# A change to a kernel

A Trainium2 kernel in Tile. Each change is traced through the code before it is run; then its result is given, and at the end why.

## The inputs

From the reference program:

~~~python
D_MODEL = 1024
BATCH = 1
SEQ = 512
DEPTH = 1
GRID_W = 64
CTX_LEN = 256
RET_HEADS = 4
RET_QK_DIM = 256
RET_V_DIM = 512
RET_CHUNK = 128
CONV_DIM = D_MODEL
CONV_WIDTH = 31
D_FF = 2816
ROPE_BASE = 10000.0
EPS = 1e-6
N_MOD = 9
RET_QK_W = RET_HEADS * RET_QK_DIM
RET_V_W = RET_HEADS * RET_V_DIM
K0 = RET_QK_W
V0 = 2 * RET_QK_W
G0 = V0 + RET_V_W
C0 = G0 + RET_V_W
GA0 = C0 + 2 * CONV_DIM
GB0 = GA0 + D_MODEL
IN_WIDTH = GB0 + D_MODEL
IN_SPLITS = (K0, V0, G0, C0, GA0, GB0)
kernel_name = 'hybrid_retention_conformer_dit'
F32 = jnp.float32
_first_inputs = setup_inputs
_narrow_inputs = setup_inputs
~~~

The reference program's inputs, by name, type and shape:

~~~text
x: float32 [1, 512, 1024]
c: float32 [1, 1024]
ctx: float32 [1, 256, 1024]
c_ctx: float32 [1024]
w_mod: float32 [1, 1024, 9216]
b_mod: float32 [1, 9216]
norm_ffn1: float32 [1, 1024]
w_ffn1_in: float32 [1, 1024, 5632]
w_ffn1_out: float32 [1, 2816, 1024]
norm_mix: float32 [1, 1024]
w_in: float32 [1, 1024, 10240]
ret_decay_f: float32 [1, 4]
ret_decay_b: float32 [1, 4]
ret_gn_w: float32 [1, 2048]
w_ret_out: float32 [1, 2048, 1024]
conv_w: float32 [1, 31, 1024]
conv_b: float32 [1, 1024]
conv_ln_w: float32 [1, 1024]
conv_ln_b: float32 [1, 1024]
w_conv_out: float32 [1, 1024, 1024]
w_out: float32 [1, 1024, 1024]
norm_ffn2: float32 [1, 1024]
w_ffn2_in: float32 [1, 1024, 5632]
w_ffn2_out: float32 [1, 2816, 1024]
final_norm: float32 [1024]
~~~

## The kernel

This version passes the check below.

~~~python
from contextlib import ExitStack
import numpy as np
import concourse.bass as bass
import concourse.tile as tile
from concourse import mybir
from concourse.masks import make_identity
from concourse._compat import with_exitstack
F32 = mybir.dt.float32
F32R = mybir.dt.float32r
BF16 = mybir.dt.bfloat16
AF = mybir.ActivationFunctionType
ALU = mybir.AluOpType
P = 128
D = 1024
KT = D // P
L = 512
LC = 256
DFF = 2816
NJ = DFF // P
GROUPS = ((0, 8), (8, 7), (15, 7))
GROUPS1 = ((0, 4), (4, 4), (8, 4), (12, 3), (15, 3), (18, 4))
STEPS_IN = (0, 2, 2, 6, 6, 8)
STEPS_OUT = (8, 6, 6, 6, 6, 0)
LA = L + LC
H = LA // 2
NH = 4
DV = 512
CW = 31
PAD = CW // 2
GRID_W = 64
EPS = 1e-6
ROPE_BASE = 10000.0
V_N1, V_NM, V_N2, V_FN, V_CB, V_LW, V_LB, V_GN, V_CW, V_BM = 0, 8, 16, 24, 32, 40, 48, 56, 72, 72 + 248
V_ALL = V_BM + 72
SX = 896
HALVES = (slice(0, 256), slice(256, 512))
SC = 640
CONV_AT = ((0, 1, 2), (3, 4), (5, 6), (7,))
MOD_STEPS = (
    [(2, b) for b in range(8)]
    + [(i, b) for b in range(8) for i in (3, 4)]
    + [(5, b) for b in range(8)]
    + [(i, b) for b in range(8) for i in (6, 7)]
    + [(8, b) for b in range(8)]
)
HOME = {"hx": "right1", "th": "left1", "tl": "left1", "wy": "left1", "sg": "left1", "wm": "left1"}
HOME.update({t: "left2" for t in ("gx", "gc", "y", "sx", "sc")})
HOME.update({t: "right2" for t in ("h", "o")})
@with_exitstack
def hybrid_layer_kernel(ctx: ExitStack, tc: tile.TileContext, a: dict, out: bass.AP):
    nc = tc.nc
    cp = ctx.enter_context(tc.tile_pool(name="cp", bufs=1))
    sp = ctx.enter_context(tc.tile_pool(name="sp", bufs=1))
    pp = ctx.enter_context(tc.tile_pool(name="pp", bufs=8, space=bass.MemoryType.PSUM))
    dp = ctx.enter_context(tc.tile_pool(name="dp", bufs=1, space=bass.MemoryType.DRAM))
    count = [0]
    pools = {}
    def open_pool(key, side):
        pools[key] = tc.alloc_tile_pool(name=key, bufs=1, side=side, reuse_waits="tile")
    def t_(shape, dt, tag, bufs=1):
        count[0] += 1
        pool = pools[HOME[tag.rstrip("0123456789")]] if tag.rstrip("0123456789") in HOME else sp
        return pool.tile(list(shape), dt, tag=tag, name=f"{tag}_{count[0]}", bufs=bufs)
    def tmp(shape=(P, 512), dt=F32):
        return t_(shape, dt, "t", 6)
    def ps(shape=(P, 512)):
        count[0] += 1
        return pp.tile(list(shape), F32, tag="ps", name=f"ps_{count[0]}")
    def f32(ap):
        return ap.bitcast(F32)
    def raw_tile(shape):
        return t_(shape, F32, "wraw", 4)
    def unit(src, n=1024):
        raw = raw_tile((P, n))
        nc.sync.dma_start(raw, src)
        hi = t_((P, n), F32R, "wh", 4)
        nc.scalar.copy(hi, raw)
        lo = t_((P, n), F32R, "wl", 4)
        nc.vector.tensor_sub(lo, raw, f32(hi))
        return hi, lo
    def units(src, n=1024):
        return [unit(src[:, i * n:(i + 1) * n], n) for i in range(2)]
    def mm3(o, w, x, first, last):
        nc.tensor.matmul(o, w[0], x[0], start=first, stop=False)
        nc.tensor.matmul(o, w[0], x[1], start=False, stop=False)
        nc.tensor.matmul(o, w[1], x[0], start=False, stop=last)
    def col(w, k, c=P):
        return w[0][:, k * c:(k + 1) * c], w[1][:, k * c:(k + 1) * c]
    def proj(o, w, xs, ks=None, c=slice(None)):
        n = len(xs)
        for k in range(n) if ks is None else ks:
            mm3(o, col(w, k), (xs[k][0][:, c], xs[k][1][:, c]), k == 0, k == n - 1)
    cs = cp.tile([P, KT, 2], F32, name="cs")
    nc.sync.dma_start(cs, a["ccT"])
    open_pool("right1", "right")
    open_pool("left1", "left")
    hx = [t_((P, LA), F32, f"hx{b}") for b in range(KT)]
    xs, cx = slice(0, L), slice(L, LA)
    vec = cp.tile([P, V_ALL], F32, name="vec")
    nc.gpsimd.dma_start(vec, a["vecs"])
    ccrow = [t_((P, D), F32, tag) for tag in ("kh", "kl")]
    crow = [raw_tile((P, D)) for _ in range(2)]
    for v in range(2):
        nc.vector.memset(crow[v], 0.0)
        nc.sync.dma_start(crow[v][0:1, :], a["cc"][:, v * D:(v + 1) * D])
    rope = cp.tile([P, 144], F32, name="rope")
    ident = cp.tile([P, P], F32, name="ident")
    make_identity(nc, ident)
    ident_h = cp.tile([P, P], F32, name="ident_h")
    nc.vector.tensor_scalar_mul(ident_h, ident, -0.5)
    ones = cp.tile([P, P], F32, name="ones")
    nc.vector.memset(ones, 1.0)
    epsb = cp.tile([P, 1], F32, name="epsb")
    nc.vector.memset(epsb, EPS)
    nc.scalar.activation(cs, cs, AF.Silu)
    first = tmp((P, P))
    nc.gpsimd.memset(first, 0.0)
    nc.gpsimd.memset(first[0:1, :], 1.0)
    ccps = []
    for v in range(2):
        nc.scalar.activation(crow[v][0:1, :], crow[v][0:1, :], AF.Silu)
        for i in range(2):
            pb, c = ps(), slice(512 * i, 512 * i + 512)
            nc.tensor.matmul(pb, first, crow[v][:, c], start=True, stop=True)
            ccps.append((ccrow[v][:, c], pb))
    mx = cp.tile([P, 72], F32, name="mx")
    mc = cp.tile([P, 40], F32, name="mc")
    dots = cp.tile([P, KT, 2, 2], F32, name="dots")
    rtags = [f"{t}{i}" for i in range(8) for t in ("th", "tl")]
    def first_mods(b):
        raw = [[t_((P, 512), F32, rtags[(4 * b + 2 * i + n) % 16]) for n in range(2)] for i in range(2)]
        for i in range(2):
            for n in range(2):
                nc.sync.dma_start(raw[i][n], a["w_mod0"][2 * b + i, :, n * 512:(n + 1) * 512])
        pm = ps()
        for k in range(KT):
            nc.tensor.matmul(pm[0:2, 0:P], cs[:, k, :], raw[0][k // 4][:, k % 4 * P:(k % 4 + 1) * P],
                             start=k == 0, stop=k == KT - 1)
        row = tmp()
        nc.vector.tensor_copy(row[0:2, 0:P], pm[0:2, 0:P])
        nc.tensor.transpose(pm[:, P:P + 2], row[0:2, 0:P], ident[0:2, 0:2])
        for n in range(2):
            c = slice(n * 512, (n + 1) * 512)
            nc.vector.scalar_tensor_tensor(tmp((P, 512), BF16), raw[1][n], 1.0, ccrow[0][:, c], ALU.mult, ALU.mult,
                                           accum_out=dots[:, b, 0, n:n + 1])
            m = tmp()
            nc.gpsimd.tensor_mul(m, raw[1][n], ccrow[1][:, c])
            nc.scalar.activation(m, m, AF.Copy, accum_out=dots[:, b, 1, n:n + 1])
        nc.vector.tensor_scalar(ab1[:, 0, b, :], pm[:, P:P + 2], bm1[:, 8 + b:9 + b], vec[:, V_N1 + b:V_N1 + b + 1],
                                ALU.add, ALU.mult)
        shift(slice(b, b + 1), 0)
    def shift(bs, v):
        t = ab1[:, 1, bs, v]
        nc.vector.tensor_add(t, dots[:, bs, v, 0], dots[:, bs, v, 1])
        nc.vector.tensor_add(t, t, vec[:, V_BM + bs.start:V_BM + bs.stop])
    def mods(n):
        i, b = MOD_STEPS[n]
        raw = t_((P, D), F32, "wm", 2)
        nc.gpsimd.dma_start(raw, a["w_mod"][n])
        j = 8 * i + b
        for v, dst in ((0, mx), (1, mc)):
            if v == 1 and i > 4:
                continue
            junk = tmp((P, D), BF16)
            nc.vector.scalar_tensor_tensor(
                junk, raw, 1.0, ccrow[v], ALU.mult, ALU.mult, accum_out=dst[:, j:j + 1])
    ab1 = cp.tile([P, 2, 8, 2], F32, name="ab1")
    deriv = {"x1": ab1[:, :, :, 0], "c1": ab1[:, :, :, 1]}
    def scale_shift(key, src, sc, sh, nrm, b, n=1):
        if key not in deriv:
            deriv[key] = cp.tile([P, 2, 8], F32, name=f"ab_{key}")
        t = deriv[key][:, :, b:b + n]
        j = 8 * sc + b
        nc.vector.tensor_add(t[:, 0, :], src[:, j:j + n], bm1[:, j:j + n])
        nc.vector.tensor_mul(t[:, 0, :], t[:, 0, :], vec[:, nrm + b:nrm + b + n])
        j = 8 * sh + b
        nc.vector.tensor_add(t[:, 1, :], src[:, j:j + n], vec[:, V_BM + j:V_BM + j + n])
    gnh = cp.tile([P, 16], F32, name="gnh")
    nc.vector.tensor_scalar_mul(gnh, vec[:, V_GN:V_GN + 16], -0.5)
    bm1 = cp.tile([P, 72], F32, name="bm1")
    nc.vector.tensor_scalar_add(bm1, vec[:, V_BM:V_BM + 72], 1.0)
    def gate_vec(key, src, i, half):
        t = cp.tile([P, 8], F32, name=f"g_{key}")
        nc.vector.tensor_add(t, src[:, 8 * i:8 * i + 8], vec[:, V_BM + 8 * i:V_BM + 8 * i + 8])
        if half:
            nc.vector.tensor_scalar_mul(t, t, 0.5)
        return t
    def square_sum(acc, src, b):
        if b == 0:
            nc.scalar.activation(acc, src, AF.Square)
            return None
        sq = tmp()[:, :src.shape[-1]]
        if b == KT - 1:
            nc.vector.tensor_mul(sq, src, src)
            return sq
        nc.scalar.activation(sq, src, AF.Square)
        nc.vector.tensor_add(acc, acc, sq)
    def rstd_sum(acc, sq, c):
        n = c.stop - c.start
        nt = n // P
        pv = ps()
        for i in range(nt):
            o = pv[:, 2 * i:2 * i + 2]
            nc.tensor.matmul(o, acc[:, c.start + i * P:c.start + (i + 1) * P], ones[:, 0:2], start=True, stop=False)
            nc.tensor.matmul(o, sq[:, i * P:(i + 1) * P], ones[:, 0:2], start=False, stop=True)
        v = tmp((P, 2, 4))
        y = v[:, 1, :nt]
        rsqrt(y, v[:, 0, :nt], pv[:, 0:2 * nt:2], 1.0 / D)
        dg = tmp()
        for i in range(nt):
            nc.vector.tensor_scalar_mul(dg[:, i * P:(i + 1) * P], ident_h, y[:, i:i + 1])
        return dg[:, :n]
    def rstd_bcast(dg):
        pr = ps()
        n = dg.shape[-1]
        nc.tensor.matmul(pr[:, :n], ones, dg, start=True, stop=True)
        return pr[:, :n]
    def preload_sqrt():
        nc.scalar.activation(tmp((P, 1)), epsb, AF.Sqrt)
    def rsqrt(y, var, src, scale):
        n = y.shape[-1]
        w = tmp((P, 8))
        root, w = w[:, 0:n], w[:, 4:4 + n]
        nc.scalar.activation(root, src, AF.Sqrt, scale=scale, bias=epsb)
        nc.vector.tensor_scalar(var, src, scale, EPS, ALU.mult, ALU.add)
        nc.vector.reciprocal(root, root)
        for i in range(n):
            c = slice(i, i + 1)
            nc.vector.scalar_tensor_tensor(w[:, c], root[:, c], var[:, c], root[:, c], ALU.mult, ALU.mult)
        nc.vector.scalar_tensor_tensor(y, w, -3.0, root, ALU.add, ALU.mult)
    def norm_mod(src, pr, t, b, hi, lo):
        v = tmp()[:, :src.shape[-1]]
        sh = t[:, 1, b:b + 1]
        nc.vector.scalar_tensor_tensor(v, src, t[:, 0, b:b + 1], pr, ALU.mult, ALU.mult)
        nc.scalar.activation(hi, v, AF.Identity, bias=sh)
        nc.vector.scalar_tensor_tensor(lo, v, sh, f32(hi), ALU.add, ALU.subtract)
    def norm_mods(src, pr, t, dst, c, blocks=range(KT)):
        for b in blocks:
            norm_mod(src[b][:, c], pr, t, b, dst[b][0][:, c], dst[b][1][:, c])
    def split(hi, lo, src):
        nc.scalar.copy(hi, src)
        nc.vector.tensor_sub(lo, src, f32(hi))
    def u_tiles():
        return [(t_((P, LA), F32R, f"uh{b}"), t_((P, LA), F32R, f"ul{b}")) for b in range(KT)]
    def part(us, c):
        return [(hi[:, c], lo[:, c]) for hi, lo in us]
    def ffn(w_in, w_out, u, tags, evac, head, tail):
        g = []
        def gated(j, pa, pb):
            s = tmp()
            nc.scalar.activation(s, pa, AF.Silu)
            nc.vector.tensor_mul(s, s, pb)
            hi, lo = t_((P, L), F32R, tags[2 * j]), t_((P, L), F32R, tags[2 * j + 1])
            split(hi, lo, s)
            g.append((hi, lo))
        for k0, nk in GROUPS:
            del g[:]
            j0 = 0
            if k0 == 0:
                for pw in head():
                    gated(j0, *pw)
                    j0 += 1
            for j in range(j0, nk):
                wa, wb = units(w_in[k0 + j])
                pa, pb = ps(), ps()
                proj(pa, wa, u)
                proj(pb, wb, u)
                gated(j, pa, pb)
            last = k0 + nk == NJ
            src = lambda mm: w_out[mm, :, 2 * k0 * P:2 * (k0 + nk) * P]
            for mm in range(2 if last else 4):
                w = units(src(mm), nk * P)
                for i in range(2):
                    px = ps()
                    proj(px, w[i], g)
                    evac(2 * mm + i, px, slice(0, L), last)
        w = units(src(2), nk * P) + units(src(3), nk * P)
        px = [ps() for _ in range(4)]
        for n, c in enumerate(HALVES):
            for i in range(4):
                proj(px[i][:, c], w[i], g, c=c)
                evac(4 + i, px[i][:, c], c, True)
                tail(4 * n + i)
    def weights(src, n=None):
        n = n or src.shape[-1]
        hi, lo = t_((P, n), F32R, "wh", 4), t_((P, n), F32R, "wl", 4)
        nc.scalar.copy(hi, src)
        nc.vector.tensor_sub(lo, src, f32(hi))
        return hi, lo
    def operands(kb):
        b1, b2 = hx[kb], hx[kb + 4]
        b11, b12, b21, b22 = b1[:, :H], b1[:, H:], b2[:, :H], b2[:, H:]
        ta, tb = t_((P, 2, H), F32, "sg", 4), t_((P, 2, H), F32, "sg", 4)
        nc.vector.tensor_sub(ta[:, 0, :], b11, b12)
        nc.vector.tensor_sub(ta[:, 1, :], b12, b22)
        nc.vector.tensor_sub(tb[:, 0, :], ta[:, 1, :], b11)
        nc.vector.tensor_add(tb[:, 1, :], b21, tb[:, 0, :])
        out = []
        for i, t in enumerate((ta, tb)):
            hi, lo = t_((P, 2, H), F32R, f"th{2 * kb + i}"), t_((P, 2, H), F32R, f"tl{2 * kb + i}")
            split(hi, lo, t)
            out += [(hi[:, n, :], lo[:, n, :]) for n in range(2)]
        return out
    def chunk(j, u, t, keep):
        r0, r1 = raw_tile((P, D)), raw_tile((P, D))
        nc.sync.dma_start(r0, a["w1i"][j, :, :D])
        nc.sync.dma_start(r1, a["w1i"][j, :, D:])
        q = D // 2
        a11, a12, a21, a22 = r0[:, :q], r0[:, q:], r1[:, :q], r1[:, q:]
        y = t_((P, q), F32, "wy")
        w0 = weights(r0)
        nc.vector.tensor_add(y, a21, a22)
        nc.vector.tensor_add(a21, a21, a11)
        w1 = weights(r1)
        w2 = weights(y)
        nc.vector.tensor_add(a11, y, a11)
        nc.vector.tensor_add(a12, a11, a12)
        w3 = weights(r0)
        lo_, hi_ = slice(0, H), slice(H, LA)
        pa, pb, pc, pd = (ps()[:, :H] for _ in range(4))
        def product(o, w, half, x, first):
            for k in range(4):
                ws = slice(half * q + k * P, half * q + (k + 1) * P)
                for n, (i, m) in enumerate(((0, 0), (0, 1), (1, 0))):
                    nc.tensor.matmul(o, w[i][:, ws], x[k][m], start=first and k == n == 0, stop=k == 3 and n == 2,
                                     skip_group_check=True)
        p1, p7 = tmp()[:, :H], tmp()[:, :H]
        s, c = t_((P, LA), F32, "sg", 4), t_((P, LA), F32, "sg", 4)
        product(pa, w0, 0, part(u[:4], lo_), True)
        nc.scalar.copy(p1, pa)
        product(pd, w1, 0, [x[1] for x in t], True)
        nc.scalar.copy(p7, pd)
        product(pa, w0, 1, part(u[4:], lo_), False)
        nc.scalar.activation(s[:, lo_], pa, AF.Silu)
        product(pd, w1, 1, [x[3] for x in t], False)
        product(pc, w2, 0, [x[0] for x in t], True)
        nc.vector.tensor_sub(p7, p7, pc)
        product(pb, w3, 0, [x[2] for x in t], True)
        nc.vector.tensor_add(p1, p1, pb)
        product(pc, w3, 1, part(u[4:], hi_), False)
        nc.vector.tensor_sub(c[:, lo_], pd, p1)
        nc.vector.tensor_sub(c[:, hi_], p7, p1)
        if not keep:
            nc.vector.tensor_add(s[:, hi_], p1, pc)
            nc.scalar.activation(s[:, hi_], s[:, hi_], AF.Silu)
            nc.vector.tensor_mul(s, s, c)
            return s
        nc.vector.tensor_mul(s[:, lo_], s[:, lo_], c[:, lo_])
        keep(s, lo_)
        nc.vector.tensor_add(s[:, hi_], p1, pc)
        nc.scalar.activation(s[:, hi_], s[:, hi_], AF.Silu)
        nc.vector.tensor_mul(s[:, hi_], s[:, hi_], c[:, hi_])
        keep(s, hi_)
    def ffn1(u):
        g = []
        def keep(j, s):
            hi, lo = t_((P, LA), F32R, f"hx{2 * j}"), t_((P, LA), F32R, f"hx{2 * j + 1}")
            split(hi, lo, s)
            g.append((hi, lo))
        def plain(pa, pb, pc):
            s = t_((P, LA), F32, "sg", 4)
            nc.scalar.activation(s[:, xs], pa, AF.Silu)
            nc.vector.tensor_mul(s[:, xs], s[:, xs], pb)
            nc.scalar.activation(s[:, cx], pc[:, 0, :], AF.Silu)
            nc.vector.tensor_mul(s[:, cx], s[:, cx], pc[:, 1, :])
            return s
        ux, uc = part(u, xs), part(u, cx)
        todo_g = [plain(*p) for p in start(ux, uc)]
        t = [operands(kb) for kb in range(4)]
        for j, s in enumerate(todo_g):
            keep(j, s)
        off = 0
        for gi, (k0, nk) in enumerate(GROUPS1):
            for j in range(2 if k0 == 0 else 0, nk):
                if k0 and j == nk - 1:
                    g.append((t_((P, LA), F32R, f"hx{2 * j}"), t_((P, LA), F32R, f"hx{2 * j + 1}")))
                    chunk(k0 + j, u, t, lambda s, c: split(g[-1][0][:, c], g[-1][1][:, c], s[:, c]))
                elif k0:
                    keep(j, chunk(k0 + j, u, t, None))
                if k0:
                    mod_step(STEPS_IN[gi] * (j + 1) // nk - STEPS_IN[gi] * j // nk)
                    continue
                wa, wb = units(a["w1i"][j])
                pa, pb, pc = ps(), ps(), ps((P, 2, LC))
                proj(pa, wa, ux)
                proj(pb, wb, ux)
                proj(pc[:, 0, :], wa, uc)
                proj(pc[:, 1, :], wb, uc)
                keep(j, plain(pa, pb, pc))
            n = 2 * nk * P
            last = k0 + nk == NJ
            gx_, gc_ = part(g, xs), part(g, cx)
            if last:
                h, hc = open_h()
            def out_units(mm):
                hi, lo = unit(a["w1o"][mm, :, off:off + n], n)
                return [(hi[:, i * n // 2:(i + 1) * n // 2], lo[:, i * n // 2:(i + 1) * n // 2]) for i in range(2)]
            for mm in () if last else range(4):
                mod_step(STEPS_OUT[gi] * (mm + 1) // 4 - STEPS_OUT[gi] * mm // 4)
                w = out_units(mm)
                px, pc = [ps() for _ in range(2)], [ps() for _ in range(2)]
                for ks in (range(nk - 1), (nk - 1,)) if mm == 0 else (range(nk),):
                    for i in range(2):
                        proj(px[i], w[i], gx_, ks)
                        proj(pc[i][:, :LC], w[i], gc_, ks)
                for i in range(2):
                    part_sum(2 * mm + i, px[i], pc[i][:, :LC])
            if last:
                w = [x for mm in range(4) for x in out_units(mm)]
                pc = [ps()[:, :LC] for _ in range(6)]
                for ks in (range(nk - 1), (nk - 1,)):
                    for i in range(6):
                        proj(pc[i], w[i], gc_, ks)
                        if ks[-1] == nk - 1:
                            evac1c(hc, i, pc[i])
                for i in (6, 7):
                    pc = ps()[:, :LC]
                    proj(pc, w[i], gc_)
                    evac1c(hc, i, pc)
                for i in range(4):
                    px = ps()
                    proj(px, w[i], gx_)
                    evac1(h, i, px, xs)
                    tail1(i - 4, h, hc)
                px = [ps() for _ in range(4)]
                for m, c in enumerate(HALVES):
                    for i in range(4):
                        proj(px[i][:, c], w[4 + i], gx_, c=c)
                        evac1(h, 4 + i, px[i][:, c], c)
                        tail1(4 * m + i, h, hc)
            off += n
            del g[:]
        return h
    whole, wholec = slice(0, L), slice(0, LC)
    def norm_start(b, c, pr, t, hi, lo):
        src = hx[b][:, c]
        v = tmp()[:, :src.shape[-1]]
        sh = t[:, 1, b:b + 1]
        nc.vector.scalar_tensor_tensor(v, src, t[:, 0, b:b + 1], pr, ALU.mult, ALU.mult)
        nc.scalar.activation(hi, v, AF.Identity, bias=sh)
        nc.vector.scalar_tensor_tensor(lo, v, sh, f32(hi), ALU.add, ALU.subtract)
        nc.scalar.activation(src, v, AF.Identity, bias=sh)
    def start(u, uc):
        for b in range(KT):
            nc.sync.dma_start(hx[b][:, xs], a["xT"][:, b, :])
        sq = [square_sum(acc, hx[b][:, xs], b) for b in range(KT)][-1]
        for o, pb in ccps:
            nc.scalar.copy(o, pb)
        w, px = [], [ps() for _ in range(4)]
        r1 = r1c = None
        done = [0, 0]
        def products(n, k1):
            for k in range(done[n], k1):
                for i in (2 * n, 2 * n + 1):
                    proj(px[i], w[i], u, (k,))
            done[n] = k1
        dg = rstd_sum(acc, sq, whole)
        for b in range(KT):
            first_mods(b)
            if b == 0:
                r1 = rstd_bcast(dg)
                w += units(a["w1i"][0])
            norm_start(b, xs, r1, deriv["x1"], *u[b])
            if b == 3:
                w += units(a["w1i"][1])
            if b == 5:
                for i in range(KT):
                    nc.sync.dma_start(hx[i][:, cx], a["ctxT"][:, i, :])
            if b >= 1:
                products(0, b - 1)
            if b >= 4:
                products(1, b - 2)
        sqc = [square_sum(accc, hx[j][:, cx], j) for j in range(KT)][-1]
        products(0, 7)
        dgc = rstd_sum(accc, sqc, wholec)
        products(1, 7)
        shift(slice(0, KT), 1)
        r1c = rstd_bcast(dgc)
        for b in range(KT):
            norm_start(b, cx, r1c, deriv["c1"], *uc[b])
        products(0, KT)
        products(1, KT)
        pc = [ps((P, 2, LC)) for _ in range(2)]
        for i in range(4):
            proj(pc[i // 2][:, i % 2, :], w[i], uc)
        nc.gpsimd.dma_start(rope, a["rope"])
        nc.gpsimd.dma_start(hdram[:, :, xs], a["xT"])
        nc.gpsimd.dma_start(hdram[:, :, cx], a["ctxT"])
        return [(px[0], px[1], pc[0]), (px[2], px[3], pc[1])]
    todo = list(range(len(MOD_STEPS)))
    hg = {key: cp.tile([P, 8], F32, name=f"g_{key}") for key in ("x1", "c1")}
    def mod_step(count):
        for _ in range(count):
            if todo:
                n = todo.pop(0)
                mods(n)
                if n < 8:
                    for key, src in (("x1", mx), ("c1", mc)):
                        nc.vector.tensor_scalar(hg[key][:, n:n + 1], src[:, 16 + n:17 + n],
                                                vec[:, V_BM + 16 + n:V_BM + 17 + n], 0.5, ALU.add, ALU.mult)
                if n == 23:
                    scale_shift("x2", mx, 4, 3, V_NM, 0, 8)
                    scale_shift("c2", mc, 4, 3, V_NM, 0, 8)
                if n == 31:
                    hg["x2"] = gate_vec("x2", mx, 5, False)
                if n == 47:
                    scale_shift("x3", mx, 7, 6, V_N2, 0, 8)
                if n == 55:
                    hg["x3"] = gate_vec("x3", mx, 8, True)
    def residual(dst, p, g, b):
        nc.vector.scalar_tensor_tensor(dst, p, g[:, b:b + 1], dst, ALU.mult, ALU.add)
    acc = t_((P, L), F32, "acc")
    accc = t_((P, LC), F32, "accc")
    hdram = dp.tile([P, KT, LA], F32, name="hdram")
    def part_sum(b, px, pc):
        r = t_((P, LA), F32, "sg", 4)
        nc.scalar.activation(r[:, xs], px, AF.Identity, scale=hg["x1"][:, b:b + 1])
        nc.scalar.activation(r[:, cx], pc, AF.Identity, scale=hg["c1"][:, b:b + 1])
        nc.gpsimd.dma_start(hdram[:, b, :], r, accum_op=ALU.add)
    def open_h():
        pools.pop("left1").release()
        open_pool("left2", "left")
        h = [t_((P, L), F32, f"gx{b}") for b in range(KT)]
        hc2 = [t_((P, 2, LC), F32, f"gc{i}") for i in range(4)]
        for i in range(4):
            nc.gpsimd.dma_start(hc2[i], hdram[:, 2 * i:2 * i + 2, cx])
        for b in range(KT):
            nc.gpsimd.dma_start(h[b], hdram[:, b, xs])
        return h, [hc2[b // 2][:, b % 2, :] for b in range(KT)]
    def evac1(h, b, p, c):
        residual(h[b][:, c], p, hg["x1"], b)
        st["sq", c.start] = square_sum(acc[:, c], h[b][:, c], b)
        nc.gpsimd.dma_start(hdram[:, b, c], h[b][:, c])
    def evac1c(hc, b, p):
        residual(hc[b], p, hg["c1"], b)
        st["sqc"] = square_sum(accc, hc[b], b)
    st = {}
    def tail1(n, h, hc):
        if n == -4:
            preload_sqrt()
            st["c"] = rstd_sum(accc, st["sqc"], wholec)
        if n == -3:
            st["rc"] = rstd_bcast(st["c"])
            u = u_tiles()
            st["u"], st["uc"] = part(u, xs), part(u, cx)
        if -3 <= n <= 0:
            norm_mods(hc, st["rc"], deriv["c2"], st["uc"], wholec, range(2 * n + 6, 2 * n + 8))
        if n == 4:
            st["a"] = rstd_sum(acc, st["sq", 0], HALVES[0])
        if n == 6:
            st["ra"] = rstd_bcast(st["a"])
        if n == 7:
            norm_mods(h, st["ra"], deriv["x2"], st["u"], HALVES[0], range(4))
    h = ffn1(u_tiles())
    pools.pop("right1").release()
    open_pool("right2", "right")
    lg = cp.tile([P, 8], F32, name="lg")
    s_ = cp.tile([P, 4, 8], F32, name="lg_s")
    dec = t_((P, 8), F32, "kl")
    nc.gpsimd.dma_start(dec, a["dec"].broadcast_to([P, 8]))
    az, e, sr, s2 = (s_[:, i, :] for i in range(4))
    nc.scalar.activation(az, dec, AF.Abs)
    nc.scalar.activation(e, az, AF.Exp, scale=-1.0)
    nc.vector.tensor_scalar_add(az, e, 2.0)
    nc.vector.reciprocal(az, az)
    nc.vector.tensor_mul(sr, e, az)
    nc.vector.tensor_mul(s2, sr, sr)
    nc.vector.tensor_scalar_mul(e, s2, 1.0 / 15)
    for k in (13, 11, 9, 7, 5, 3):
        nc.vector.scalar_tensor_tensor(e, e, 1.0 / k, s2, ALU.add, ALU.mult)
    nc.vector.scalar_tensor_tensor(e, e, 1.0, sr, ALU.add, ALU.mult)
    nc.vector.tensor_scalar_min(az, dec, 0.0)
    nc.vector.scalar_tensor_tensor(lg, e, -2.0, az, ALU.mult, ALU.add)
    uc, u = st["uc"], st["u"]
    def head2(n):
        if n == 0:
            st["b"] = rstd_sum(acc, st["sq", 256], HALVES[1])
            norm_mods(h, st["ra"], deriv["x2"], u, HALVES[0], range(4, KT))
        if n == 2:
            norm_mods(h, rstd_bcast(st["b"]), deriv["x2"], u, HALVES[1])
    ypart = dp.tile([P, KT, NH, L], F32, name="ypart")
    conv = []
    def conv_chunk(j):
        wa, wg = units(a["w_cv"][j])
        pa, pg = ps(), ps()
        proj(pg, wg, u)
        proj(pa, wa, u)
        y = t_((P, L + 2 * PAD), F32, "y", 2)
        nc.gpsimd.memset(y[:, 0:PAD], 0.0)
        nc.gpsimd.memset(y[:, PAD + L:], 0.0)
        s = tmp()
        nc.scalar.activation(s, pg, AF.Sigmoid)
        nc.vector.tensor_mul(y[:, PAD:PAD + L], s, pa)
        o = t_((P, L), F32, f"h{j}")
        p0 = tc.cur_priority
        tc.cur_priority = p0 + 500
        w0 = V_CW + j * CW
        nc.vector.tensor_scalar(
            o, y[:, 0:L], vec[:, w0:w0 + 1], vec[:, V_CB + j:V_CB + j + 1], ALU.mult, ALU.add)
        for t in range(1, CW):
            nc.vector.scalar_tensor_tensor(
                o, y[:, t:t + L], vec[:, w0 + t:w0 + t + 1], o, ALU.mult, ALU.add)
        tc.cur_priority = p0
        conv.append(o)
    def roped(p, half, hi, lo):
        if half == 0:
            cs, sn = rope[:, 0:8], rope[:, 8:16]
            br = lambda x, q: x[q].unsqueeze(2).broadcast_to([x[q].shape[0], 8, GRID_W])
        else:
            cs, sn = rope[:, 16:80], rope[:, 80:144]
            br = lambda x, q: x[q].unsqueeze(1).broadcast_to([x[q].shape[0], 8, GRID_W])
        v3 = lambda x, q: x[q].rearrange("p (r w) -> p r w", w=GRID_W)
        t1, t2 = tmp(), tmp()
        al, lw, up = slice(0, P), slice(0, 64), slice(64, P)
        nc.vector.tensor_mul(v3(t1, al), v3(p, al), br(cs, al))
        nc.vector.tensor_mul(v3(t2, lw), v3(p, up), br(sn, up))
        nc.vector.tensor_mul(v3(t2, up), v3(p, lw), br(sn, lw))
        nc.vector.tensor_add(t1, t1, t2)
        split(hi, lo, t1)
    def windows(strip, off, n):
        w = strip[:, off:off + n]
        return bass.AP(w.tensor, w.offset, [list(w.ap[0]), [P, 2], [1, n]])
    def strips(hd):
        gf, gb = lg[:, hd:hd + 1], lg[:, 4 + hd:5 + hd]
        sx = t_((P, SX), F32, "sx")
        sc = t_((P, SC), F32, "sc")
        for strip, name, n, op in ((sx, "dist_x", SX, nc.vector.tensor_mul), (sc, "dist_c", SC, nc.vector.tensor_add)):
            d0, d1 = raw_tile((P, n)), raw_tile((P, n))
            nc.sync.dma_start(d0, a[name][:, 0, :])
            nc.sync.dma_start(d1, a[name][:, 1, :])
            nc.scalar.activation(strip, d0, AF.Exp, scale=gf)
            nc.scalar.activation(d1, d1, AF.Exp, scale=gb)
            op(strip, strip, d1)
        return sx, sc
    todo_conv = [list(c) for c in CONV_AT]
    def conv_at(hd):
        if todo_conv[hd]:
            conv_chunk(todo_conv[hd].pop(0))
    def retention(hd):
        kch = t_((P, 2, LC), F32R, "gc6")
        kcl = t_((P, 2, LC), F32R, "gc7")
        kh = t_((P, 2, L), F32R, "kh")
        kl = t_((P, 2, L), F32R, "kl")
        q = []
        def keys_c(wk):
            pc = ps((P, 2, LC))
            for i in range(2):
                proj(pc[:, i, :], wk[i], uc)
                if hd == 0:
                    head2(i)
            nc.scalar.activation(kch, pc, AF.Copy, scale=0.25)
            nc.vector.scalar_tensor_tensor(kcl, pc, 0.25, f32(kch), ALU.mult, ALU.subtract)
        def rotated(w, halves, hook=None):
            px = [ps() for _ in w]
            for c in halves:
                for i in range(len(w)):
                    proj(px[i][:, c], w[i], u, c=c)
                if hook:
                    hook()
                    hook = None
            return px
        def keys(px):
            for i in range(2):
                roped(px[i], i, kh[:, i, :], kl[:, i, :])
        def queries(px):
            for i in range(2):
                hi, lo = t_((P, L), F32R, f"gx{12 + 2 * i}"), t_((P, L), F32R, f"gx{13 + 2 * i}")
                roped(px[i], i, hi, lo)
                q.append((hi, lo))
        if hd == 0:
            w = units(a["w_k"][hd])
            keys_c(w)
            w += units(a["w_q"][hd])
            px = rotated(w, HALVES, lambda: head2(2))
            keys(px[:2])
            queries(px[2:])
            sx, sc = strips(hd)
            conv_at(hd)
        else:
            queries(rotated(units(a["w_q"][hd]), (whole,)))
            wk = units(a["w_k"][hd])
            keys(rotated(wk, (whole,)))
            sx, sc = strips(hd)
            keys_c(wk)
        v = []
        def values():
            pv = [ps() for _ in range(6)]
            for half in range(2):
                wv = units(a["w_v"][hd, half])
                for i in range(2):
                    for tb in range(6):
                        for kk in range(2):
                            k = 4 * half + 2 * i + kk
                            src, o = (u[k], tb * P) if tb < 4 else (uc[k], (tb - 4) * P)
                            mm3(pv[tb], (src[0][:, o:o + P], src[1][:, o:o + P]),
                                col(wv[i], kk, DV), k == 0, k == KT - 1)
            for tb in range(6):
                hi, lo = t_((P, DV), F32R, f"gx{2 * tb}"), t_((P, DV), F32R, f"gx{2 * tb + 1}")
                split(hi, lo, pv[tb])
                v.append((hi, lo))
        on, gate = [], []
        def gates(i, w):
            pg = ps()
            proj(pg, w, u)
            g = t_((P, 2, L), F32, "kh" if i < 2 else "kl") if i % 2 == 0 else gate[-1][0]
            nc.scalar.activation(g[:, i % 2, :], pg, AF.Silu)
            gate.append((g, g[:, i % 2, :]))
        for nh in range(2):
            qs = slice(nh * 256, (nh + 1) * 256)
            pt = []
            for i in range(3):
                pq = ps((P, 2, 256))
                for jj in range(2):
                    mb = 2 * i + 1 - jj
                    for kb in range(2):
                        if mb < 4:
                            ks = slice(mb * P, (mb + 1) * P)
                            w = kh[:, kb, ks], kl[:, kb, ks]
                        else:
                            ks = slice((mb - 4) * P, (mb - 3) * P)
                            w = kch[:, kb, ks], kcl[:, kb, ks]
                        mm3(pq[:, jj, :], w, (q[kb][0][:, qs], q[kb][1][:, qs]), kb == 0, kb == 1)
                s = tmp((P, 2, 256))
                if i < 2:
                    dw = windows(sx, 384 - P * (2 * i + 1) + nh * 256, 256)
                else:
                    dw = windows(sc, nh * 256, 256)
                nc.vector.tensor_mul(s, pq, dw)
                hi, lo = t_((P, 2, 256), F32R, f"gc{i}"), t_((P, 2, 256), F32R, f"gc{3 + i}")
                split(hi, lo, s)
                pt.append((hi, lo))
            if nh == 0:
                values()
                conv_at(hd)
            else:
                wr = units(a["w_rg"][2 * hd])
                for i in range(2):
                    gates(i, wr[i])
            for nb in range(2):
                tb = 2 * nh + nb
                po = ps()
                for mb in range(6):
                    hi, lo = pt[mb // 2]
                    w = (hi[:, 1 - mb % 2, nb * P:(nb + 1) * P], lo[:, 1 - mb % 2, nb * P:(nb + 1) * P])
                    mm3(po, w, v[mb], mb == 0, mb == 5)
                bs = tmp((P, 16))
                nc.vector.bn_stats(bs[:, 0:6], po)
                nc.vector.bn_aggr(bs[:, 6:8], bs[:, 0:6])
                rsqrt(bs[:, 9:10], bs[:, 8:9], bs[:, 7:8], 1.0)
                o = t_((P, DV), F32, f"o{tb}")
                nc.vector.tensor_scalar(o, po, bs[:, 6:7], bs[:, 9:10], ALU.subtract, ALU.mult)
                on.append(o)
        r = []
        def gated(db):
            pt = ps()
            for tb in range(4):
                nc.tensor.transpose(pt[:, tb * P:(tb + 1) * P], on[tb][:, db * P:(db + 1) * P], ident)
            gn = 4 * hd + db
            s = gate[db][1]
            nc.vector.scalar_tensor_tensor(s, pt, gnh[:, gn:gn + 1], s, ALU.mult, ALU.mult)
            hi, lo = t_((P, L), F32R, f"gx{2 * db}"), t_((P, L), F32R, f"gx{2 * db + 1}")
            split(hi, lo, s)
            r.append((hi, lo))
        wr = units(a["w_rg"][2 * hd + 1])
        for i in range(2):
            gates(2 + i, wr[i])
        for db in range(4):
            gated(db)
        conv_at(hd)
        for half in range(2):
            w = units(a["w_ro"][hd, half])
            py = [ps() for _ in range(4)]
            for k in range(4):
                for n in range(4):
                    ws = slice(k * 256 + (n % 2) * P, k * 256 + (n % 2 + 1) * P)
                    mm3(py[n], (w[n // 2][0][:, ws], w[n // 2][1][:, ws]), r[k], k == 0, k == 3)
            for n in range(4):
                yo = tmp()
                nc.scalar.copy(yo, py[n])
                nc.gpsimd.dma_start(ypart[:, 4 * half + n, hd, :], yo)
    for hd in range(NH):
        retention(hd)
    ret, gcv, z = [], [], []
    ztags = [f"gx{i}" for i in range(8, 16)] + [f"gc{i}" for i in range(8)]
    def layer_norm(m):
        if m == 0:
            acc = t_((P, L), F32, "acc")
            nc.vector.tensor_add(acc, conv[0], conv[1])
            for j in range(2, KT):
                nc.vector.tensor_add(acc, acc, conv[j])
            nc.vector.tensor_scalar_mul(acc, acc, 1.0 / D)
            st["acc"] = acc
        if m == 1:
            pm = ps()
            nc.tensor.matmul(pm, ones, st["acc"], start=True, stop=True)
            for j in range(KT):
                nc.vector.tensor_sub(conv[j], conv[j], pm)
            acc = st["acc"] = t_((P, L), F32, "acc")
            st["sq"] = [square_sum(acc, conv[j], j) for j in range(KT)][-1]
        if m == 3:
            st["dg"] = rstd_sum(st["acc"], st["sq"], whole)
        if m == 4:
            st["rl"] = rstd_bcast(st["dg"])
        for j in range(2 * (m - 4), 2 * (m - 3)) if m >= 4 else ():
            nc.vector.tensor_mul(conv[j], conv[j], st["rl"])
            s = tmp()
            nc.scalar.activation(s, conv[j], AF.Silu, scale=vec[:, V_LW + j:V_LW + j + 1], bias=vec[:, V_LB + j:V_LB + j + 1])
            hi, lo = t_((P, L), F32R, ztags[2 * j]), t_((P, L), F32R, ztags[2 * j + 1])
            split(hi, lo, s)
            z.append((hi, lo))
    for m in range(KT):
        wa, wb = units(a["w_gab"][m])
        pa, pb = ps(), ps()
        proj(pa, wa, u)
        proj(pb, wb, u)
        yp = [raw_tile((P, 2, L)) for _ in range(2)]
        for i in range(2):
            nc.gpsimd.dma_start(yp[i], ypart[:, m, 2 * i:2 * i + 2, :])
        s = tmp()
        nc.scalar.activation(s, pa, AF.Sigmoid)
        if m < 4:
            g = t_((P, L), F32, f"o{m}")
        else:
            if m % 2 == 0:
                g2 = t_((P, 2, L), F32, "kh" if m == 4 else "kl")
            g = g2[:, m % 2, :]
        nc.scalar.activation(g, pb, AF.Sigmoid)
        gcv.append(g)
        nc.vector.tensor_add(yp[0], yp[0], yp[1])
        nc.vector.tensor_add(yp[0][:, 0, :], yp[0][:, 0, :], yp[0][:, 1, :])
        o = t_((P, L), F32, f"gx{m}")
        nc.vector.tensor_mul(o, yp[0][:, 0, :], s)
        ret.append(o)
        layer_norm(m)
    mg = part(u_tiles(), xs)
    for mm in range(4):
        w = units(a["w_co"][mm])
        for i in range(2):
            m = 2 * mm + i
            pc = ps()
            proj(pc, w[i], z)
            s = tmp()
            nc.vector.tensor_mul(s, gcv[m], pc)
            nc.vector.tensor_add(s, s, ret[m])
            split(*mg[m], s)
    h = [t_((P, L), F32, f"h{b}") for b in range(KT)]
    for b in range(KT):
        nc.gpsimd.dma_start(h[b], hdram[:, b, xs])
    acc = t_((P, L), F32, "acc")
    def evac_o(m, p, c):
        residual(h[m][:, c], p, hg["x2"], m)
        st["sq", c.start] = square_sum(acc[:, c], h[m][:, c], m)
    for mm in range(2):
        w = units(a["w_o"][mm])
        for i in range(2):
            po = ps()
            proj(po, w[i], mg)
            evac_o(2 * mm + i, po, whole)
    w = units(a["w_o"][2]) + units(a["w_o"][3])
    preload_sqrt()
    po = [ps() for _ in range(4)]
    u = [(t_((P, L), F32R, f"gx{2 * b}"), t_((P, L), F32R, f"gx{2 * b + 1}")) for b in range(KT)]
    for n, c in enumerate(HALVES):
        for i in range(4):
            proj(po[i][:, c], w[i], mg, c=c)
            evac_o(4 + i, po[i][:, c], c)
            if (n, i) == (1, 0):
                st["a"] = rstd_sum(acc, st["sq", 0], HALVES[0])
            if (n, i) == (1, 2):
                norm_mods(h, rstd_bcast(st["a"]), deriv["x3"], u, HALVES[0])
    acc3 = acc
    acc = t_((P, L), F32, "accc")
    def head3():
        ws = units(a["w2i"][0]) + units(a["w2i"][1])
        px = [ps() for _ in range(4)]
        for n, c in enumerate(HALVES):
            for i in range(4):
                proj(px[i][:, c], ws[i], u, c=c)
                if (n, i) == (0, 0):
                    dg = rstd_sum(acc3, st["sq", 256], HALVES[1])
                if (n, i) == (0, 2):
                    norm_mods(h, rstd_bcast(dg), deriv["x3"], u, HALVES[1])
        return [(px[0], px[1]), (px[2], px[3])]
    def evac2(b, p, c, last):
        residual(h[b][:, c], p, hg["x3"], b)
        if last:
            st["sf", c.start] = square_sum(acc[:, c], h[b][:, c], b)
    def finish(n, pr):
        c = HALVES[n]
        for b in range(KT):
            if b % 2 == 0:
                o = tmp((P, 2, 256))
            nc.vector.scalar_tensor_tensor(
                o[:, b % 2, :], h[b][:, c], vec[:, V_FN + b:V_FN + b + 1], pr, ALU.mult, ALU.mult)
            if b % 2 == 1:
                (nc.sync, nc.scalar)[b // 2 % 2].dma_start(out[n, :, b - 1:b + 1, :], o)
    def tail3(n):
        if n == 0:
            preload_sqrt()
        if n == 4:
            st["fa"] = rstd_sum(acc, st["sf", 0], HALVES[0])
        if n == 5:
            finish(0, rstd_bcast(st["fa"]))
    ffn(a["w2i"], a["w2o"], u, [f"{t}{i}" for t in ("gc", "uh") for i in range(8)], evac2, head3, tail3)
    finish(1, rstd_bcast(rstd_sum(acc, st["sf", 256], HALVES[1])))
    for key in ("left2", "right2"):
        pools.pop(key).release()
def _constants():
    half = P
    inv = (np.float32(ROPE_BASE) ** (-np.arange(0, half, 2, dtype=np.float32) / np.float32(half))).astype(np.float32)
    rows = np.arange(8, dtype=np.float32)
    cols = np.arange(GRID_W, dtype=np.float32)
    parts = []
    for pos in (rows, cols):
        ang = (inv[:, None] * pos[None, :]).astype(np.float32).astype(np.float64)
        c, s = np.cos(ang) * 0.25, np.sin(ang) * 0.25
        parts += [np.concatenate([c, c]), np.concatenate([s, -s])]
    rope = np.concatenate(parts, axis=1).astype(np.float32)
    p = np.arange(P)[:, None]
    d = np.arange(SX)[None, :] - 384 - p
    dist_x = np.stack([np.maximum(d, 0), np.maximum(-d, 0)], axis=1).astype(np.float32)
    j = np.arange(SC)[None, :]
    dist_c = np.stack([np.maximum(j + 128 - p, 0), np.maximum(640 - j + p, 0)], axis=1).astype(np.float32)
    return rope, dist_x, dist_c
def _layout(x, c, ctx, c_ctx, w_mod, b_mod, norm_ffn1, w_ffn1_in, w_ffn1_out, norm_mix, w_in, ret_decay_f,
            ret_decay_b, ret_gn_w, w_ret_out, conv_w, conv_b, conv_ln_w, conv_ln_b, w_conv_out, w_out, norm_ffn2,
            w_ffn2_in, w_ffn2_out, final_norm):
    def chans(v):
        return v.reshape(-1, P).T
    def square(w):
        k, n = w.shape
        return w.reshape(k // P, P, n // 256, 2, P).transpose(2, 1, 3, 0, 4).reshape(n // 256, P, -1)
    def halves(w):
        k, n = w.shape
        return w.reshape(k // P, P, 2, n // 256, P).transpose(3, 1, 2, 0, 4).reshape(n // 256, P, -1)
    def out_groups(w, groups):
        return np.concatenate([square(w[k0 * P:(k0 + nk) * P]) for k0, nk in groups], axis=2)
    wm = w_mod[0].T.reshape(9, 8, P, D)
    wn = w_mod[0][:, D:2 * D].reshape(KT, P, 8, P).transpose(2, 1, 0, 3).reshape(8, P, -1)
    wi = w_in[0]
    q0, k0, v0, g0, c0, ga0 = 0, 1024, 2048, 4096, 6144, 8192
    wv = wi[:, v0:g0].reshape(2, 4, P, NH, DV).transpose(3, 0, 2, 1, 4).reshape(NH, 2, P, -1)
    wro = w_ret_out[0].reshape(NH, 4, P, 2, 2, 256).transpose(0, 3, 2, 4, 1, 5).reshape(NH, 2, P, -1)
    vecs = [chans(v) for v in (norm_ffn1[0], norm_mix[0], norm_ffn2[0], final_norm, conv_b[0], conv_ln_w[0],
                               conv_ln_b[0], ret_gn_w[0])]
    vecs.append(conv_w[0].reshape(CW, KT, P).transpose(2, 1, 0).reshape(P, -1))
    vecs.append(chans(b_mod[0]))
    rope, dist_x, dist_c = _constants()
    return {
        "xT": x[0].T.reshape(KT, P, L).transpose(1, 0, 2),
        "ctxT": ctx[0].T.reshape(KT, P, LC).transpose(1, 0, 2),
        "ccT": np.stack([c[0].reshape(KT, P).T, c_ctx.reshape(KT, P).T], axis=2),
        "cc": np.concatenate([c[0], c_ctx])[None, :],
        "dec": np.concatenate([ret_decay_f[0], ret_decay_b[0]])[None, :],
        "vecs": np.concatenate(vecs, axis=1),
        "w_mod0": np.stack([w for b in range(8) for w in (wn[b], wm[0, b])]),
        "w_mod": np.stack([wm[i, b] for i, b in MOD_STEPS]),
        "w1i": halves(w_ffn1_in[0]),
        "w1o": out_groups(w_ffn1_out[0], GROUPS1),
        "w_q": square(wi[:, q0:k0]),
        "w_k": square(wi[:, k0:v0]),
        "w_v": wv,
        "w_rg": square(wi[:, g0:c0]),
        "w_cv": halves(wi[:, c0:ga0]),
        "w_gab": halves(wi[:, ga0:]),
        "w_ro": wro,
        "w_co": square(w_conv_out[0]),
        "w_o": square(w_out[0]),
        "w2i": halves(w_ffn2_in[0]),
        "w2o": out_groups(w_ffn2_out[0], GROUPS),
        "rope": rope,
        "dist_x": dist_x,
        "dist_c": dist_c,
    }
def kernel(**inputs):
    import concourse.bacc as _bacc
    from concourse.bass_utils import run_bass_kernel_spmd as _run
    laid = _layout(**{k: np.asarray(v) for k, v in inputs.items()})
    nc = _bacc.Bacc("TRN2", target_bir_lowering=False, num_devices=1, dynamic_dma_scratch_size=4096)
    arrays, args = {}, {}
    for name, v in laid.items():
        v = np.ascontiguousarray(v)
        arrays[f"in_{name}"] = v
        args[name] = nc.dram_tensor(f"in_{name}", v.shape, mybir.dt.from_np(v.dtype), kind="ExternalInput").ap()
    out = nc.dram_tensor("out_dram", (2, P, KT, L // 2), F32, kind="ExternalOutput").ap()
    with tile.TileContext(nc) as tc:
        hybrid_layer_kernel(tc, args, out)
    r = _run(nc, [arrays], core_ids=[0])
    o = r.results[0]["out_dram"]
    return np.ascontiguousarray(o.transpose(0, 3, 2, 1).reshape(1, L, D))
~~~

## The check

Each version is built for the chip and then run in the instruction-level simulator with its race detector on. The run must end, and the outputs must be finite and agree with the reference within bounds. A version can fail by a data race, a semaphore race, a deadlock, NaN or inf, wrong values, a read of memory that it has not written, or a refusal by the build. The simulator fills memory that was never written with NaN and refuses most reads of bytes that still belong to an earlier tile. Tile gives a tile its slot at its first write; tiles of one tag take their slots in the order in which the code first writes them, while other ready work may be reordered; a deadlock over slots is found when the kernel is built.

## Change 1, to the kernel above

~~~diff
--- before.py
+++ after.py
@@ -301,7 +301,7 @@
             split(hi, lo, t)
             out += [(hi[:, n, :], lo[:, n, :]) for n in range(2)]
         return out
-    def chunk(j, u, t, keep):
+    def chunk(j, u, t, beside, keep):
         r0, r1 = raw_tile((P, D)), raw_tile((P, D))
         nc.sync.dma_start(r0, a["w1i"][j, :, :D])
         nc.sync.dma_start(r1, a["w1i"][j, :, D:])
@@ -332,6 +332,7 @@
         nc.scalar.copy(p7, pd)
         product(pa, w0, 1, part(u[4:], lo_), False)
         nc.scalar.activation(s[:, lo_], pa, AF.Silu)
+        beside()
         product(pd, w1, 1, [x[3] for x in t], False)
         product(pc, w2, 0, [x[0] for x in t], True)
         nc.vector.tensor_sub(p7, p7, pc)
@@ -371,14 +372,16 @@
             keep(j, s)
         off = 0
         for gi, (k0, nk) in enumerate(GROUPS1):
+            steps = spread(STEPS_IN[gi], 2 * nk - 1)
+            beside = lambda: mod_step(next(steps))
             for j in range(2 if k0 == 0 else 0, nk):
                 if k0 and j == nk - 1:
                     g.append((t_((P, LA), F32R, f"hx{2 * j}"), t_((P, LA), F32R, f"hx{2 * j + 1}")))
-                    chunk(k0 + j, u, t, lambda s, c: split(g[-1][0][:, c], g[-1][1][:, c], s[:, c]))
+                    chunk(k0 + j, u, t, beside, lambda s, c: split(g[-1][0][:, c], g[-1][1][:, c], s[:, c]))
                 elif k0:
-                    keep(j, chunk(k0 + j, u, t, None))
+                    keep(j, chunk(k0 + j, u, t, beside, None))
+                    beside()
                 if k0:
-                    mod_step(STEPS_IN[gi] * (j + 1) // nk - STEPS_IN[gi] * j // nk)
                     continue
                 wa, wb = units(a["w1i"][j])
                 pa, pb, pc = ps(), ps(), ps((P, 2, LC))
@@ -395,8 +398,8 @@
             def out_units(mm):
                 hi, lo = unit(a["w1o"][mm, :, off:off + n], n)
                 return [(hi[:, i * n // 2:(i + 1) * n // 2], lo[:, i * n // 2:(i + 1) * n // 2]) for i in range(2)]
+            steps = spread(STEPS_OUT[gi], 8)
             for mm in () if last else range(4):
-                mod_step(STEPS_OUT[gi] * (mm + 1) // 4 - STEPS_OUT[gi] * mm // 4)
                 w = out_units(mm)
                 px, pc = [ps() for _ in range(2)], [ps() for _ in range(2)]
                 for ks in (range(nk - 1), (nk - 1,)) if mm == 0 else (range(nk),):
@@ -405,6 +408,7 @@
                         proj(pc[i][:, :LC], w[i], gc_, ks)
                 for i in range(2):
                     part_sum(2 * mm + i, px[i], pc[i][:, :LC])
+                    beside()
             if last:
                 w = [x for mm in range(4) for x in out_units(mm)]
                 pc = [ps()[:, :LC] for _ in range(6)]
@@ -489,6 +493,8 @@
         return [(px[0], px[1], pc[0]), (px[2], px[3], pc[1])]
     todo = list(range(len(MOD_STEPS)))
     hg = {key: cp.tile([P, 8], F32, name=f"g_{key}") for key in ("x1", "c1")}
+    def spread(total, slots):
+        return (total * (i + 1) // slots - total * i // slots for i in range(slots))
     def mod_step(count):
         for _ in range(count):
             if todo:
@@ -547,10 +553,6 @@
             norm_mods(hc, st["rc"], deriv["c2"], st["uc"], wholec, range(2 * n + 6, 2 * n + 8))
         if n == 4:
             st["a"] = rstd_sum(acc, st["sq", 0], HALVES[0])
-        if n == 6:
-            st["ra"] = rstd_bcast(st["a"])
-        if n == 7:
-            norm_mods(h, st["ra"], deriv["x2"], st["u"], HALVES[0], range(4))
     h = ffn1(u_tiles())
     pools.pop("right1").release()
     open_pool("right2", "right")
@@ -574,8 +576,10 @@
     uc, u = st["uc"], st["u"]
     def head2(n):
         if n == 0:
+            ra = rstd_bcast(st["a"])
+            norm_mods(h, ra, deriv["x2"], u, HALVES[0], range(4))
             st["b"] = rstd_sum(acc, st["sq", 256], HALVES[1])
-            norm_mods(h, st["ra"], deriv["x2"], u, HALVES[0], range(4, KT))
+            norm_mods(h, ra, deriv["x2"], u, HALVES[0], range(4, KT))
         if n == 2:
             norm_mods(h, rstd_bcast(st["b"]), deriv["x2"], u, HALVES[1])
     ypart = dp.tile([P, KT, NH, L], F32, name="ypart")
@@ -645,9 +649,10 @@
         def keys_c(wk):
             pc = ps((P, 2, LC))
             for i in range(2):
-                proj(pc[:, i, :], wk[i], uc)
-                if hd == 0:
-                    head2(i)
+                for ks in (range(4), range(4, KT)):
+                    proj(pc[:, i, :], wk[i], uc, ks)
+                    if hd == i == ks[0] == 0:
+                        head2(0)
             nc.scalar.activation(kch, pc, AF.Copy, scale=0.25)
             nc.vector.scalar_tensor_tensor(kcl, pc, 0.25, f32(kch), ALU.mult, ALU.subtract)
         def rotated(w, halves, hook=None):
@@ -655,9 +660,9 @@
             for c in halves:
                 for i in range(len(w)):
                     proj(px[i][:, c], w[i], u, c=c)
-                if hook:
-                    hook()
-                    hook = None
+                    if hook:
+                        hook()
+                        hook = None
             return px
         def keys(px):
             for i in range(2):
@@ -674,8 +679,8 @@
             px = rotated(w, HALVES, lambda: head2(2))
             keys(px[:2])
             queries(px[2:])
+            conv_at(hd)
             sx, sc = strips(hd)
-            conv_at(hd)
         else:
             queries(rotated(units(a["w_q"][hd]), (whole,)))
             wk = units(a["w_k"][hd])
~~~

### Trace

1. The hunks, in order.
 - `chunk` takes a new parameter `beside` and calls it after the Silu into `s[:, lo_]`. Through `mod_step` this touches tags `wm` and `t` and the tiles `mx`, `mc`, `hg`.
 - In the `ffn1` group loop, `steps = spread(STEPS_IN[gi], 2 * nk - 1)` and a lambda replace the `mod_step` call after each chunk.
 - In the output loop, `spread(STEPS_OUT[gi], 8)` is used; the `mod_step` at the head of each `mm` is removed, and `beside()` follows each `part_sum`.
 - `spread` is defined beside `mod_step`.
 - `tail1` loses n == 6 and n == 7; `head2(0)` gains the broadcast of `st["a"]` and `norm_mods` for blocks 0..3.
 - `keys_c` splits the contraction into k 0..3 and 4..7, with `head2(0)` between them for i = 0. It touches one `ps` bank.
 - `rotated` calls its hook after the first i of the first half.
 - For head 0, `conv_at` comes before `strips`: tags `wraw`, `y`, `h0`, `sx`, `sc`.

2. Does the generator run dry? `beside` looks up `steps` late, so it follows the rebinding. For nk = 4 with k0 = 4, chunks j = 0, 1, 2 take two calls each and j = 3 takes one: 7 = 2*4 - 1. For nk = 3 it is 2 + 2 + 1 = 5. The output loop makes 4 * 2 = 8 calls. The totals are 24 from STEPS_IN and 32 from STEPS_OUT, which is 56, the length of `MOD_STEPS`. `spread` is bound before `h = ffn1(u_tiles())`. No StopIteration arises.

3. Can a `wm` tile be asked for after `left1` is released? `open_h` runs only when `last` is true, and then the `mm` loop is `()`. The eight steps of the last group's input run inside its chunks, before `open_h`. This closes.

4. In `chunk`, `beside()` sits between products on `pa` and `pd`. `mods` issues one DMA, one or two Vector instructions and a bf16 `tmp((P, D), BF16)` of 2048 bytes, the same as a 512-column F32 tile. At that point `p1` and `p7` hold two of the six `t` slots; each `junk` has only its writing instruction. Four slots stay free to rotate, and no product waits on them. No deadlock here.

5. Now the order between the modulation steps and their readers. `part_sum(b, ...)` reads `scale=hg["x1"][:, b:b + 1]` and `scale=hg["c1"][:, b:b + 1]`. The only writer of those tiles is in `mod_step`: `if n < 8: ... nc.vector.tensor_scalar(hg[key][:, n:n + 1], ...)`. The tiles come from `hg = {key: cp.tile([P, 8], F32, ...)}` with no memset. `first_mods` writes `ab1` and `dots`, never `hg`.
 - Old group 0: at mm = 0 `mod_step(8 * 1 // 4 - 0)` = 2 steps ran first, writing columns 0 and 1, and `part_sum(0)` and `part_sum(1)` followed. At mm = 3, columns 6 and 7 were written before blocks 6 and 7.
 - New group 0: are any steps run before the output loop? `STEPS_IN[0]` is 0, and with k0 == 0 the j loop starts at 2 and never calls `beside()`. `start` does not call `mod_step` either. So `todo` still begins with n = 0.
 - mm = 0, i = 0: `part_sum(0, px[0], pc[0][:, :LC])` reads column 0 of both tiles. Only then does `beside()` take `next(steps)` = 8*1//8 - 0 = 1 and write column 0.
 - mm = 1, i = 1: `part_sum(3, ...)` reads column 3 with n = 0, 1, 2 done; column 3 is written after it.
 - mm = 3, i = 1: `part_sum(7, ...)` reads column 7; n = 7 runs afterwards.
 Every block of group 0 is one step ahead of its gate.

6. Could the scheduler place the writer first anyway? Dependencies are tracked from the traced order of accesses. The Scalar read of column b is traced before the Vector write of column b, so the write is a write after a read and must follow it. Ready work may be reordered, but not across that dependency. Nor is there an earlier tile's data under the name: for b = 0, `hg["x1"]` has no write of any kind yet, so its first access is a read, before the first write at which a tile gets its slot. The failing access is therefore the Scalar `activation` in `part_sum(0)`, reading a [P, 1] pointer scalar nobody wrote. If the read were let through, the fill is NaN, and `nc.gpsimd.dma_start(hdram[:, b, :], r, accum_op=ALU.add)` would add NaN to the residual; that comes after the read.

7. The `t` slots around the moved norm. After `st["a"]` come the squares for b = 5, 6, 7 of the second half; then `head2(0)` reads `dg` in the broadcast before v0..v3 are written. The b = 7 square is held across v0..v3, which is five tiles, and `rstd_sum` reads it before its own temporaries. The `dg` in `st["b"]` is held across v4..v7. Six slots suffice.

8. PSUM in `keys_c`: `pc[:, 0, :]` finishes k = 0..7 before `pc[:, 1, :]` issues its start at k = 0, so the bank-wide clear of written bits that the Trainium skill's PSUM page describes does not cut an open group. The matmuls of `head2(0)` go to other `ps` tiles. Live tiles are at most `pc`, `ra` and the sum tile here, then `pc`, four `px` and the second broadcast, within eight banks.

9. `rotated`: the hook writes u columns 256..511 while px[1..3] read 0..255, and the second-half reads are traced later. All of u's first half is written in `head2(0)`, before `rotated`. `conv_at` before `strips` only changes the order of `wraw` tiles; `conv_chunk` reads u after both halves exist, and `sx`, `sc` are first read later in the score loop. These close.

10. Weighing: the one fault is in the output loop of group 0, and it holds on every schedule, since the gate column is produced after its consumer in traced order. It is met first at `part_sum(0)`, as a read of never-written memory; NaN would only be its consequence. The forecast is a read of unwritten bytes of `hg["x1"]`.

Verdict before the run: it reads memory that it has not written, or goes out of bounds (chance of passing: 2 in 100).

### Result

The version read memory that it had not written, or went out of bounds.

~~~text
RuntimeError: Attempt to read data for sbuf tensor g_x1_126 (id: 32) accessed memory that's uninitialized
~~~

## Trying a fix

Steps 5 and 6 found it: `g_x1_126` is `hg["x1"]`, read by `part_sum(0)` before any write. `beside()` after `part_sum` set it off. The repair must trace step b before block b; swapping these calls keeps the finer spread. `hg["c1"]` has the same slip.

~~~diff
--- before.py
+++ after.py
@@ -408,6 +408,6 @@
                         proj(pc[i][:, :LC], w[i], gc_, ks)
                 for i in range(2):
+                    beside()
                     part_sum(2 * mm + i, px[i], pc[i][:, :LC])
-                    beside()
             if last:
                 w = [x for mm in range(4) for x in out_units(mm)]
~~~

In group 0 each of the eight calls takes one step, so step 2 * mm + i writes both gate columns just before `part_sum` reads them. Later groups find all columns written, and the step total stays 56. `mods` takes no PSUM bank, and its `wm` and `t` tiles do not wait on the following `part_sum`. The moved norm, never reached before, could hide a second fault, but the slot counts of its tiles close. Chance of passing: 92 in 100.

The patched version passed the check.

The pass confirms that every gate column is now written before its block reads it; on a chip the patched version was not run. This is a cure, since each read follows its write. It gives up only issuing a step behind the `part_sum` of its block; the finer spread and the moved norm stay. One step taken ahead of the `mm` loop in group 0 could serve too. The change's other hunks were not tested singly.

## Why change 1 failed

The rule comes from the message and the check: most reads of bytes never written are refused, this one included. Before the change, `mod_step` at the head of each `mm` protected these lines, writing two columns ahead of their two blocks in the first group. A chip would be harmed too (not run): by the code, the read precedes the write in traced order, so the partial sums would be scaled by whatever bytes lay there.

The trace in hindsight. The forecast was right. Steps 5 and 6, which decide the case, hold. One clause of step 9 is inexact: `sx` and `sc` are first read inside `strips`, by `op(strip, strip, d1)`, and not only in the score loop; that read follows the write of the strip and changes nothing. Step 3 places all eight steps of the last group inside its chunks: three of them run from the `beside()` after `keep`, between chunks; all eight still come before `open_h`, so its conclusion stands. The result settles that the read is refused as uninitialised before any NaN could reach `hdram`. The message does not name the instruction, so the trace's pick of `part_sum(0)` stays likely. The other closures, on generator counts, `wm` lifetime, `t` slots, `pc` grouping and the moved hooks, agree with the patched version's pass in the simulator, though no run tested them one by one. The trace named no second fault, and none showed.

To carry over. When steps that produce per-block values are spread out and moved around their consumers, run the first group by hand and check that step b is issued before block b reads its column, especially where the earlier quota is zero.
